# A change to a kernel

A Trainium2 kernel in raw Bass. Each change is traced through the code before it is run; then its result is given, and at the end why.

## The inputs

From the reference program:

~~~python
D_MODEL = 1024
BATCH = 1
SEQ = 256
DEPTH = 1
GRID_W = 64
D_MIX = D_MODEL
HEAD_DIM = 64
N_Q_HEADS = 8
N_KV_HEADS = 2
GQA_GROUP = N_Q_HEADS // N_KV_HEADS
ATTN_W = N_Q_HEADS * HEAD_DIM
KV_W = N_KV_HEADS * HEAD_DIM
LRU_W = D_MIX - ATTN_W
LRU_BLOCKS = 8
LRU_BW = LRU_W // LRU_BLOCKS
LRU_C = 8.0
CONV_W = 4
CONV_PAD_L = 2
ROPE_THETA = 10000.0
ROPE_HALF = HEAD_DIM // 2
Q_BLOCK = 128
N_EXPERTS = 32
TOP_K = 4
D_FF = D_MODEL
SWIGLU_ALPHA = 1.702
SWIGLU_LIMIT = 7.0
MOE_BLOCK = 256
NORM_EPS = 1e-5
IN_W = ATTN_W + 2 * KV_W + 2 * LRU_W
DEPTH_2 = 2
MEM_LEN = 256
N_EVEN = (DEPTH_2 + 1) // 2
N_ODD = DEPTH_2 // 2
EPS = 1e-6
A_HEADS = 4
A_WIDTH = D_MODEL // 2
HEAD_DIM_2 = A_WIDTH // A_HEADS
IDX_HEADS = 16
IDX_DIM = 64
TOPK_MAX = 256
ROPE_THETA_2 = 500000.0
POOL_WINDOWS = (2, 4, 8, 16)
B_WIDTH = D_MODEL - A_WIDTH
POOL_GROUP = B_WIDTH // len(POOL_WINDOWS)
AB_SIZES = (A_WIDTH, A_WIDTH, A_WIDTH, B_WIDTH, IDX_HEADS * IDX_DIM, IDX_HEADS, IDX_DIM)
C_HEADS = 4
def setup_inputs(seed=0):
    out = dict(first_inputs(seed))
    for name, value in second_inputs(seed + 1).items():
        if name != "x":
            out[name + "_2"] = value
    return out
def setup_inputs(seed=0):
    import zlib
    import numpy as np
    out = dict(_drawn_inputs(seed))
    spreads = {}
    factors = {'b_gate': 7.039,
     'b_up': 8.0,
     'b_down': 6.932,
     'norm_cross_2': 8.0,
     'norm_mem_2': 5.876,
     'a_q_norm_2': 8.0,
     'a_k_norm_2': 8.0,
     'conv_b_in_2': 5.544,
     'conv_dw_b_2': 3.117,
     'conv_ln_b_2': 6.406,
     'cross_q_norm_2': 8.0,
     'cross_k_norm_2': 8.0}
    for name, (base, spread) in spreads.items():
        noise = np.random.default_rng([zlib.crc32(name.encode()), seed]).standard_normal(out[name].shape)
        drawn = base * np.exp(spread * noise) if base else spread * noise
        out[name] = __import__('jax').numpy.asarray(drawn.astype(out[name].dtype))
    for name, factor in factors.items():
        out[name] = (out[name] * factor).astype(out[name].dtype)
    return out
~~~

## The kernel

This version passes the check below. Parts that the changes do not touch are left out, as marked.

~~~python
from contextlib import ExitStack
import numpy as np
import concourse.bass as bass
from concourse import mybir
F32 = mybir.dt.float32
I32 = mybir.dt.int32
ALU = mybir.AluOpType
ACT = mybir.ActivationFunctionType
AX = mybir.AxisListType.X
P = 128
T = 256
D = 1024
C = D // P
UNIT = 2048
RING = 12
E = 32
NARROW = 64
WIDE = 128
BLOCKS = T // WIDE
FF2 = 2816
NG = FF2 // 256
TAPS = 31
ROUNDS = 64 // 8
FAR = -3.0e38
TAKEN = -3.4e38
PLAN = [("lru_x", 2), ("q", 2), ("lru_w", 1), ("lru_gate", 2), ("kv", 1), ("cv0", 4), ("ck0", 4),
# ... lines 27 to 31 left out
AT = {}
N_UNITS = 0
# ... lines 34 to 36 left out
HELD = 8
EARLY = AT["w_out"]
assert EARLY % HELD == 0 and RING == 12
MOE_AT = AT["moe"] - EARLY
def slot_of(u):
    return u % HELD if u < EARLY else (u - EARLY) % RING
def loads_of(u):
    if u < EARLY:
        return u // HELD + 1
    return (u - EARLY) // RING + 1 + (EARLY // HELD if slot_of(u) < HELD else 0)
def expert_slot(j):
    return (MOE_AT + j) % RING
def expert_loads(j):
    return loads_of(AT["moe"] + j)
VECS = [("norm1", 8), ("norm2", 8), ("final", 8), ("mix0", 8), ("mix1", 8), ("cross0", 8), ("cross1", 8),
# ... lines 52 to 55 left out
VAT = {}
NV = 0
for _name, _n in VECS:
    VAT[_name] = NV
    NV += _n
TABLES = [("cos1", T), ("sin1", T), ("cos2", T), ("sin2", T), ("cos3", T), ("sin3", T), ("rot1", P),
          ("rot2", P), ("rot3", P), ("ident", P), ("ones", P), ("heads", P), ("before", P), ("iota", T),
          ("far", 2 * T), ("rcount", 64)]
TAT = {}
NT = 0
for _name, _n in TABLES:
    TAT[_name] = NT
    NT += _n
RES = {1: 0, 4: 1, 5: 2, 6: 3, 7: 4, 8: 5}
def ffn_gate_unit(g):
    return 3 * g - 1 if g else 0
class Chain:
    def __init__(self, eng, sem, offset=0):
        self.eng, self.sem, self.offset, self.n = eng, sem, offset, 0
    def mark(self, ins):
        ins.then_inc(self.sem, 1)
        self.n += 1
    def settle(self):
        self.eng.wait_ge(self.sem, self.offset + self.n)
    def link(self, ins):
        self.mark(ins)
        self.settle()
def build(nc, x, mem, stream, vecs, tables, moe_b, b_down, w_router, b_router, mem_kv, out):
    with ExitStack() as ctx:
        def sb(name, shape, dt=F32):
            return ctx.enter_context(nc.sbuf_tensor(name, shape, dt))
        def sem(name):
            return ctx.enter_context(nc.semaphore(name))
        ring = sb("ring", [P, RING, UNIT])
        xT = sb("xT", [P, C, T])
        xn = sb("xn", [P, C, T])
        sq = sb("sq", [P, C, T])
        B = sb("B", [P, 12560])
        vec = sb("vec", [P, NV])
        tab = sb("tab", [P, NT])
        mbias = sb("mbias", [P, E * 16])
        wr = sb("wr", [P, C, E])
        br = sb("br", [P, E])
        tsq = sb("tsq", [P, 2, 512])
        tv = sb("tv", [P, 2, 512])
        prob = sb("prob", [P, 2, 2, T])
        pT = sb("pT", [P, 2, 2, T])
        std = sb("std", [P, 512])
        rinv = sb("rinv", [P, 512])
        small = sb("small", [P, 32])
        mx = sb("mx", [P, 2])
        rs = sb("rs", [P, 2])
        lam3 = sb("lam3", [P, 24])
        m8b = sb("m8b", [P, 2, 8])
        ksum = sb("ksum", [P, 16])
        flag = sb("flag", [P, 1], I32)
        load = sb("load", [P, E], I32)
        PS = [ctx.enter_context(nc.psum_tensor(f"bank{i}", [P, 512], F32)) for i in range(8)]
        def V(name, i=0, n=1):
            return vec[:, VAT[name] + i:VAT[name] + i + n]
        def tb(name):
            return tab[:, TAT[name]:TAT[name] + dict(TABLES)[name]]
        def reg(a, *shape, rows=P):
            n = int(np.prod(shape))
            v = B[0:rows, a:a + n]
            if len(shape) == 2:
                return v.rearrange("p (a b) -> p a b", a=shape[0])
            if len(shape) == 3:
                return v.rearrange("p (a b c) -> p a b c", a=shape[0], b=shape[1])
            return v
        def two(bank):
            return PS[bank][:, :].rearrange("p (a t) -> p a t", a=2)
        def over(ap, n):
            return ap.unsqueeze(1).broadcast_to((P, n, ap.shape[-1]))
        def along(ap, n):
            return ap.unsqueeze(2).broadcast_to((ap.shape[0], ap.shape[1], n))
        lxp = reg(0, 4, 260)
        gtmp = reg(0, 4, T)
# ... lines 134 to 151 left out
        G = reg(7680, 2, E + 1)
# ... lines 153 to 160 left out
        GT = reg(8192, T, rows=E)
# ... lines 162 to 184 left out
        def held(i, a):
            return ring[:, HELD + i, :].rearrange("p (a b) -> p a b", a=a)
# ... lines 187 to 196 left out
        ON_PE = (6, 7)
        NDIAG = 6
        diag = reg(7000, NDIAG, P)
        GATE_BANKS = (4, 5, 6, 7, 0, 1, 4, 5)
# ... lines 201 to 213 left out
            cv_ready k_spilled v_spilled kv_back cq_raw cqsq_ready cqstat_mm cqstd_ready cqn_ready
            f_sig f_h conv_sig hp_ready diag_ready dwc_mm hc_pe hc_dve lnsum_mm lnd_ready lnsq_ready lnvar_mm
            lnstd_ready lnz_ready lnsig_ready yc_ready out_stored""".split()
        S = {n: sem(n) for n in names}
        moe_sem_names = """sel_ready selT_mm selT_ready xs_mm xs_ready y_mm y_ready scat_mm chain chain2 passed
            g_mm g_ready u_mm u_ready tg_mm tu_mm sig_in sig_ready h_ready
            g_mm2 g_ready2 u_mm2 u_ready2 tg_mm2 tu_mm2 sig_in2 sig_ready2 h_ready2""".split()
        M = {n: sem(f"moe_{n}") for n in moe_sem_names}
        ROUND = ("", "2")
        block = ctx.enter_context(nc.Block())
        @block.sync
        def _(sp):
            sp.dma_start(xT[:], x).then_inc(S["x_loaded"], 16)
            for dst, src in ((vec, vecs), (tab, tables)):
                sp.dma_start(dst[:], src).then_inc(S["consts_loaded"], 16)
            for u in range(HELD):
                if u == 4:
                    sp.dma_start(ring[:, HELD, :], mem).then_inc(S["mem_loaded"], 16)
                sp.dma_start(ring[:, u, :], stream[u]).then_inc(landed[u], 16)
            for dst, src in ((wr, w_router), (br, b_router), (mbias, moe_b)):
                sp.dma_start(dst[:], src).then_inc(S["router_loaded"], 16)
            for u in range(HELD, EARLY + RING):
                if slot_of(u) == HELD:
                    sp.wait_ge(S["k_spilled"], 32)
                    sp.wait_ge(S["v_spilled"], 32)
                    sp.wait_ge(S["units_done"], EARLY)
                elif slot_of(u) < HELD:
                    sp.wait_ge(S["units_done"], u - HELD + 1)
                sp.dma_start(ring[:, slot_of(u), :], stream[u]).then_inc(landed[slot_of(u)], 16)
            turns = (N_UNITS - EARLY) // RING
            with sp.Fori(1, turns) as i:
                for s in range(RING):
                    sp.wait_ge(S["units_done"], i * RING + (EARLY + s - RING + 1))
                    sp.dma_start(ring[:, s, :], stream[i * RING + (EARLY + s)]).then_inc(landed[s], 16)
            for u in range(EARLY + turns * RING, N_UNITS):
                sp.wait_ge(S["units_done"], u - RING + 1)
                sp.dma_start(ring[:, slot_of(u), :], stream[u]).then_inc(landed[slot_of(u)], 16)
            for j in range(4):
                sp.wait_ge(S["res_ready"], 4 * 6 + j + 1)
                sp.dma_start(out[:, 2 * j:2 * j + 2, :], xT[:, 2 * j:2 * j + 2, :]).then_inc(S["out_stored"], 16)
            sp.wait_ge(S["out_stored"], 64)
        @block.gpsimd
        def _(pool):
            pool.memset(lxp[:, :, 0:2], 0.0).then_inc(S["pads_ready"], 1)
            pool.memset(lxp[:, :, 258:260], 0.0).then_inc(S["pads_ready"], 1)
            pool.memset(kz[:, :, :], 0.0).then_inc(S["pads_ready"], 1)
            pool.wait_ge(S["cv_ready"], 4)
            pool.dma_start(mem_kv[1], ring[:, HELD + 2, :]).then_inc(S["v_spilled"], 16)
            pool.wait_ge(S["kn_ready"], 2)
            pool.dma_start(mem_kv[0], ring[:, HELD + 1, :]).then_inc(S["k_spilled"], 16)
            pool.wait_ge(S["kn_ready"], 4)
            pool.dma_start(mem_kv[2], ring[:, HELD, :]).then_inc(S["k_spilled"], 16)
            pool.wait_ge(S["cv_ready"], 8)
            pool.dma_start(mem_kv[3], ring[:, HELD + 2, :]).then_inc(S["v_spilled"], 16)
            pool.wait_ge(S["res_ready"], 4)
            pool.dma_start(bd[:, :], b_down).then_inc(S["bd_loaded"], 16)
            pool.memset(G[:, :, E:E + 1], 0.0).then_inc(S["pads_ready"], 1)
            pool.memset(key[:, :, E:E + 1], -1.0)
            pool.memset(key2[:, :, E:E + 1], -1.0).then_inc(S["pads_ready"], 1)
            pool.memset(lg[:, :, E:E + 4], 3.0e38).then_inc(S["pads_ready"], 1)
            pool.wait_ge(S["xmoe_ready"], 4)
            pool.memset(iz[:, :, :], 0.0).then_inc(S["pads_ready"], 1)
            pool.memset(up[:, :, 0:16], 0.0).then_inc(S["pads_ready"], 1)
            pool.wait_ge(S["o_ready"], 12)
            pool.dma_start(ckn[0][:, :, :], mem_kv[0].rearrange("p (a t) -> p a t", a=8)).then_inc(S["kv_back"], 16)
            pool.dma_start(cvt[0][:, :, :], mem_kv[1].rearrange("p (a t) -> p a t", a=2)).then_inc(S["kv_back"], 16)
            pool.wait_ge(S["res_ready"], 4 * 3)
            pool.dma_start(ckn[1][:, :, :], mem_kv[2].rearrange("p (a t) -> p a t", a=8)).then_inc(S["kv_back"], 16)
            pool.dma_start(cvt[1][:, :, :], mem_kv[3].rearrange("p (a t) -> p a t", a=2)).then_inc(S["kv_back"], 16)
            pool.wait_ge(S["res_ready"], 4 * 4)
            pool.memset(hp[:, :, 0:30], 0.0).then_inc(S["pads_ready"], 1)
        @block.tensor
        def _(pe):
            def tile(u, t, n=P):
                return ring[:, slot_of(u), t * P:t * P + n]
            def await_unit(u):
                pe.wait_ge(landed[slot_of(u)], 16 * loads_of(u))
            def stationary(u, dst, rhs, ready=None):
                await_unit(u)
                for m in range(2):
                    for k in range(C):
                        if ready is not None and m == 0:
                            pe.wait_ge(ready[0], ready[1] + k + 1)
                        mm = pe.matmul(dst[:, m, :], tile(u, m * C + k), rhs[:, k, :], start=(k == 0),
                                       stop=(k == C - 1))
                mm.then_inc(S["units_done"], 1)
            def stat_pair(n, j):
                pe.wait_ge(S["sq_ready"], 4 * n + j + 1)
                for c in (2 * j, 2 * j + 1):
                    mm = pe.matmul(PS[4][:, 0:T], tb("ones"), sq[:, c, :], start=(c == 0), stop=(c == C - 1))
                if j == 3:
                    mm.then_inc(S["stat_mm"], 1)
            def output_linear(first, rhs, n, ready=None):
                for j in range(4):
                    stationary(first + j, two(j), rhs, ready if j == 0 else None)
                    if j and n is not None:
                        stat_pair(n, j - 1)
                if n is not None:
                    stat_pair(n, 3)
            def heads(first, count, score, output, fill=None, fill_sum=None):
                def scores(a):
                    if a - first >= 2:
                        pe.wait_ge(S["exp_done"], a - 1)
                    score(a, two(2 + a % 2)).then_inc(S["score_mm"], 1)
                def outputs(a):
                    pe.wait_ge(S["probs_ready"], a + 1)
                    if a >= 2:
                        pe.wait_ge(S["pT_ready"], a - 1)
                    bank = two(6 + a % 2)
                    for kb in range(2):
                        for b in range(2):
                            mm = pe.transpose(bank[:, kb, b * P:(b + 1) * P],
                                              prob[:, a % 2, b, kb * P:(kb + 1) * P], tb("ident"))
                    mm.then_inc(S["pT_mm"], 1)
                    if a + 2 < first + count:
                        scores(a + 2)
                    pe.wait_ge(S["pT_ready"], a + 1)
                    if a >= 2:
                        pe.wait_ge(S["o_ready"], a - 1)
                    if fill_sum:
                        fill_sum(a)
                    output(a, two(4 + a % 2)).then_inc(S["o_mm"], 1)
                scores(first)
                scores(first + 1)
                for a in range(first, first + count):
                    if fill:
                        fill(a)
                    outputs(a)
            pe.wait_ge(S["consts_loaded"], 32)
            for j in range(4):
                stat_pair(0, j)
            stationary(AT["lru_x"], two(0), xn, (S["xn_ready"], 0))
            stationary(AT["lru_x"] + 1, two(1), xn)
            for j in range(4):
                pe.wait_ge(S["msq_ready"], j + 1)
                for c in (2 * j, 2 * j + 1):
                    mm = pe.matmul(PS[7][:, 0:T], tb("ones"), kst[0][:, c, :], start=(c == 0), stop=(c == C - 1))
            mm.then_inc(S["mstat_mm"], 1)
            stationary(AT["q"], two(2), xn)
            stationary(AT["q"] + 1, two(3), xn)
            u = AT["lru_w"]
            await_unit(u)
            pe.wait_ge(S["xc_ready"], 4)
            for n in range(8):
                if n == 3:
# ... lines 359 to 412 left out
            def memory_keys(a):
                l, j = a // 4, a % 4
                if a == 0:
                    pe.wait_ge(S["cv_ready"], 4)
                else:
                    pe.wait_ge(S["ck_raw"], a)
                if a in (5, 6):
                    key_scales(0, a - 5, 1)
                stationary(AT[f"ck{l}"] + j, two(0), memn, (S["memn_ready"], 8) if a == 4 else None)
            def key_scales(l, i, bank):
                pe.wait_ge(S["krec_ready"], l + 1)
                if i or l:
                    pe.wait_ge(S["kn_ready"], 2 * l + (i if l == 0 else 0))
                for h in range(2):
                    for b in range(2):
                        at = 8 * l + 4 * i + 2 * h + b
                        mm = pe.matmul(PS[bank][:, h * T + b * P:h * T + (b + 1) * P],
                                       ksum[:, at:at + 1].broadcast_to((P, P)), tb("ident"), start=True, stop=True)
                mm.then_inc(S["kb_mm"], 1)
            def key_sums(a):
                pe.wait_ge(S["cksq_ready"], a + 1)
                for b in range(2):
                    for c in range(2):
                        pe.matmul(PS[4 + a % 2][:, T + b:T + b + 1], tsq[:, a % 2, c * T + b * P:c * T + (b + 1) * P],
                                  tb("ones")[:, 0:1], start=(c == 0), stop=(c == 1))
            def score1(a, bank):
                pe.wait_ge(S["qn_ready"], 3)
                for b in range(2):
                    mm = pe.matmul(bank[:, b, :], qg[:, a % 4, b * P:(b + 1) * P], kz[:, a // 4, :],
                                   start=True, stop=True)
                return mm
            def output1(a, bank):
                for kb in range(2):
                    mm = pe.matmul(bank[:, 0, :], vt1[:, kb, :], pT[:, a % 2, kb, :], start=(kb == 0),
                                   stop=(kb == 1))
                return mm
# ... lines 449 to 496 left out
            def select_T(n):
                pe.wait_ge(M["sel_ready"], n + 1)
                for tk in range(2):
                    mm = pe.matmul(PS[7][:, tk * P:(tk + 1) * P], selg[:, tk, :], tb("ident"), start=True,
                                   stop=True)
                mm.then_inc(M["selT_mm"], 1)
            def gather(n):
                pe.wait_ge(M["sel_ready"], n + 1)
                for c in range(C):
                    for tk in range(2):
                        mm = pe.matmul(PS[4 + c // 4][:, (c % 4) * WIDE:(c % 4 + 1) * WIDE],
                                       xtok[:, tk, c * P:(c + 1) * P], sel[:, tk, :], start=(tk == 0),
                                       stop=(tk == 1))
                mm.then_inc(M["xs_mm"], 1)
            def await_expert_unit(e, j):
                pe.wait_ge(landed[expert_slot(j)], e * 16 + 16 * expert_loads(j))
            def turn(n, w, kind):
                pe.wait_ge(M[("g_ready", "u_ready")[kind] + ROUND[w]], n + 1)
                for c in range(4):
                    mm = pe.transpose(PS[6 + kind][:, c * P:(c + 1) * P],
                                      (gA, uA)[kind][w][:, c * P:(c + 1) * P], tb("ident"))
                mm.then_inc(M[("tg_mm", "tu_mm")[kind] + ROUND[w]], 1)
# ... lines 519 to 606 left out
            def tokens_of(e):
                return pe.value_load(load[0:1, bass.ds(e, 1)], min_val=0, max_val=T)
# ... lines 609 to 658 left out
            def index_scores(h):
                pe.wait_ge(S["iqn_ready"], 5)
                if h >= 2:
                    pe.wait_ge(S["relu_ready"], h - 1)
                for b in range(2):
                    mm = pe.matmul(two(h % 2)[:, b, :], iqr[:, h // 2, b * P:(b + 1) * P], iz[:, h % 2, :],
                                   start=True, stop=True)
                mm.then_inc(S["iscore_mm"], 1)
# ... lines 667 to 699 left out
            def score2(a, bank):
                pe.wait_ge(S["dqn_ready"], 4)
                h = a - 8
                for b in range(2):
                    mm = pe.matmul(bank[:, b, :], dqk[:, h, b * P:(b + 1) * P], dqk[:, 4 + h, :],
                                   start=True, stop=True)
                return mm
            def output2(a, bank):
                h = a - 8
                for kb in range(2):
                    mm = pe.matmul(bank[:, 0, :], dv[:, kb, h * P:(h + 1) * P], pT[:, a % 2, kb, :],
                                   start=(kb == 0), stop=(kb == 1))
                return mm
# ... lines 713 to 727 left out
                def score(a, bank):
                    h = (a - 12) % 4
                    pe.wait_ge(S["cqn_ready"], 4 * l + 4)
                    for b in range(2):
                        for c in range(2):
                            mm = pe.matmul(bank[:, b, :], cqn[l][:, 2 * h + c, b * P:(b + 1) * P],
                                           ckn[l][:, 2 * h + c, :], start=(c == 0), stop=(c == 1))
                    return mm
                def output(a, bank):
                    h = (a - 12) % 4
                    for c in range(2):
                        for kb in range(2):
                            mm = pe.matmul(bank[:, c, :], cvt[l][:, kb, 256 * h + c * P:256 * h + (c + 1) * P],
                                           pT[:, a % 2, kb, :], start=(kb == 0), stop=(kb == 1))
                    return mm
# ... lines 743 to 745 left out
            def head_sum(p):
                pe.wait_ge(S["cqsq_ready"], p + 1)
                if p:
                    pe.wait_ge(S["cqstd_ready"], p)
                for c in range(2):
                    mm = pe.matmul(PS[5][:, T:2 * T], tb("ones"), tsq[:, p % 2, c * T:(c + 1) * T],
                                   start=(c == 0), stop=(c == 1))
                mm.then_inc(S["cqstat_mm"], 1)
# ... lines 754 to 769 left out
            def down(l, g, at):
                u = at[0]
                at[0] += 1
                await_unit(u)
                pe.wait_ge(S["f_h"], NG * l + g + 1)
                for m in range(C):
                    for kk in range(2):
                        mm = pe.matmul(PS[m // 2][:, (m % 2) * T:(m % 2 + 1) * T], tile(u, kk * C + m),
                                       fh[g % 2][:, kk, :], start=(g == 0 and kk == 0 and m % 2 == 0),
                                       stop=(g == NG - 1 and kk == 1), skip_group_check=True)
                mm.then_inc(S["units_done"], 1)
# ... lines 781 to 793 left out
            for i, c in enumerate((0, 1, 2, 3) + ON_PE + (4, 5)):
                if c in ON_PE:
                    pe.wait_ge(S["hc_pe"], ON_PE.index(c) + 1)
                else:
                    pe.wait_ge(S["hc_dve"], c + 1)
                mm = pe.matmul(PS[0][:, 0:T], tb("ones"), hc[:, c, :], start=(i == 0), stop=(i == C - 1))
            mm.then_inc(S["lnsum_mm"], 1)
            for j in range(4):
                pe.wait_ge(S["lnsq_ready"], j + 1)
                for c in (2 * j, 2 * j + 1):
                    mm = pe.matmul(PS[1][:, 0:T], tb("ones"), sq[:, c, :], start=(c == 0), stop=(c == C - 1))
            mm.then_inc(S["lnvar_mm"], 1)
            output_linear(AT["conv_out"], yc, 7, (S["yc_ready"], 0))
            cross(1)
            ffn(1)
            assert AT["ffn1"] + 3 * NG == N_UNITS
        @block.scalar
        def _(act):
            chain = Chain(act, S["act_chain"])
            def f(out_, in_, fn, **kw):
                return act.activation(out_, in_, fn, **kw)
            def squares(n, j, sem_=None, value=None, src=None):
                if n == 0:
                    act.wait_ge(S["x_loaded"], 16)
                elif n == 3:
                    act.wait_ge(S["xn_ready"], 16 + 2 * j + 2)
                elif n == 2:
                    act.wait_ge(S["xmoe_ready"], j + 1)
                else:
                    act.wait_ge(S["res_ready"], 4 * RES[n] + j + 1)
                f(sq[:, 2 * j:2 * j + 2, :], xT[:, 2 * j:2 * j + 2, :], ACT.Square).then_inc(S["sq_ready"], 1)
            def deviation(n, eps):
                act.wait_ge(S["stat_mm"], n + 1)
                f(std[:, 0:T], PS[4][:, 0:T], ACT.Sqrt, scale=1.0 / D, bias=V(eps)).then_inc(S["std_ready"], 1)
            def norm(n, eps="eps6"):
                for j in range(4):
                    squares(n, j)
                deviation(n, eps)
            def heads(first, count, scale, src, evacuate, fill=None, fill_sum=None):
                def exps(a):
                    act.wait_ge(S["nmax_ready"], a + 1)
                    if a >= 2:
                        act.wait_ge(S["pT_mm"], a - 1)
                        act.wait_ge(S["probs_ready"], a - 1)
                    for b in range(2):
                        e_ = f(prob[:, a % 2, b, :], src(a)[:, b, :], ACT.Exp, scale=scale,
                               bias=small[:, 2 * (a % 2) + b:2 * (a % 2) + b + 1],
                               accum_out=small[:, 4 + 2 * (a % 2) + b:5 + 2 * (a % 2) + b])
                    e_.then_inc(S["exp_done"], 1)
                exps(first)
                for a in range(first, first + count):
                    if a + 1 < first + count:
                        exps(a + 1)
                    if fill:
                        fill(a)
                    act.wait_ge(S["pT_mm"], a + 1)
                    if a >= 2:
                        act.wait_ge(S["o_mm"], a - 1)
                    f(pT[:, a % 2, :, :], two(6 + a % 2), ACT.Copy).then_inc(S["pT_ready"], 1)
                    act.wait_ge(S["o_mm"], a + 1)
                    if fill_sum:
                        fill_sum(a)
                    evacuate(a, two(4 + a % 2)).then_inc(S["o_ready"], 1)
            act.wait_ge(S["consts_loaded"], 32)
            norm(0, "eps5")
            act.wait_ge(S["pads_ready"], 3)
            act.wait_ge(S["lam_exp"], 1)
            chain.mark(f(small[:, 16:24], small[:, 16:24], ACT.Exp))
            act.wait_ge(S["mem_loaded"], 16)
            for j in range(4):
                f(kst[0][:, 2 * j:2 * j + 2, :], memT[:, 2 * j:2 * j + 2, :], ACT.Square).then_inc(S["msq_ready"], 1)
            for j in range(2):
                act.wait_ge(S["units_done"], j + 1)
                f(lxp[:, 2 * j:2 * j + 2, 2:2 + T], two(j), ACT.Copy).then_inc(S["lx_ready"], 1)
            act.wait_ge(S["mstat_mm"], 1)
            f(rmem, PS[7][:, 0:T], ACT.Sqrt, scale=1.0 / D, bias=V("eps6")).then_inc(S["mstd_ready"], 1)
            for j in range(2):
                act.wait_ge(S["units_done"], AT["q"] + j + 1)
                f(tsq[:, j, :], PS[2 + j][:, :], ACT.Square).then_inc(S["qsq_ready"], 1)
                f(qg[:, 2 * j:2 * j + 2, :], two(2 + j), ACT.Identity, scale=V("gq"))\
                    .then_inc(S["qraw_ready"], 1)
            for n in range(8):
# ... lines 876 to 885 left out
            for j in range(2):
                act.wait_ge(S["hstat_mm"], j + 1)
                f(hstd[j], PS[6 + j][:, :], ACT.Sqrt, scale=1.0 / 64, bias=V("eps6")).then_inc(S["hstd_ready"], 1)
            for j in range(2):
                act.wait_ge(S["units_done"], AT["lru_gate"] + j + 1)
# ... lines 891 to 893 left out
            f(vt1[:, :, :], PS[5][:, T:2 * T].rearrange("p (a b) -> p a b", a=2), ACT.Copy)
            f(qg[:, 4, :], PS[5][:, 0:T], ACT.Identity, scale=V("gk")).then_inc(S["vk_ready"], 1)
            act.wait_ge(S["rot_mm"], 3)
            f(hstd[2], PS[4][:, 0:T], ACT.Sqrt, scale=1.0 / 64, bias=V("eps6")).then_inc(S["hstd_ready"], 1)
            act.wait_ge(S["r_ready"], 1)
            act.wait_ge(S["lru_ev"], 8)
# ... lines 900 to 906 left out
            def copy_values(l, i, bank):
                if i < 3:
                    act.wait_ge(S["cv_mm"], 3 * l + i + 1)
                else:
                    act.wait_ge(S["units_done"], AT[f"cv{l}"] + 4)
                if l and i == 0:
                    act.wait_ge(S["v_spilled"], 16)
                f(vst[:, i // 2, 512 * (i % 2):512 * (i % 2) + 512], PS[bank][:, :], ACT.Copy)\
                    .then_inc(S["cv_ready"], 1)
            def key_chunks(a):
                l, j = a // 4, a % 4
                act.wait_ge(S["units_done"], AT[f"ck{l}"] + j + 1)
                if a >= 2:
                    act.wait_ge(S["o_mm"], a - 1)
                if a == 4:
                    act.wait_ge(S["memn_ready"], 16)
                f(tsq[:, a % 2, :], PS[0][:, :], ACT.Square).then_inc(S["cksq_ready"], 1)
                for c in range(2):
                    last = f(kst[l][:, 2 * j + c, :], two(0)[:, c, :], ACT.Identity, scale=V(f"ckg{l}", c))
                last.then_inc(S["ck_raw"], 1)
            def key_deviations(a):
                chain.mark(f(ksum[:, 2 * a:2 * a + 2], PS[4 + a % 2][:, T:T + 2], ACT.Copy))
                if a % 4 == 3:
                    chain.settle()
                    part = ksum[:, 2 * a - 6:2 * a + 2]
                    f(part, part, ACT.Sqrt, scale=1.0 / T, bias=V("eps6")).then_inc(S["kstd_ready"], 1)
            for i in range(4):
                copy_values(0, i, i % 2)
            act.wait_ge(S["m_ready"], 1)
            f(th[:, :, :], th[:, :, :], ACT.Sqrt).then_inc(S["mult_ready"], 1)
            act.wait_ge(S["ginner_ready"], 1)
            f(gtmp[:, :, :], gtmp[:, :, :], ACT.Sigmoid, scale=2.0 * float(np.sqrt(2.0 / np.pi)))\
# ... lines 939 to 943 left out
            act.wait_ge(S["o_ready"], 8)
            f(sq[:, 0:4, :], at1[:, :, :], ACT.Square).then_inc(S["osq_ready"], 1)
            act.wait_ge(S["lru_ready"], 1)
            f(sq[:, 4:8, :], xc[:, :, :], ACT.Square).then_inc(S["osq_ready"], 1)
            act.wait_ge(S["ostat_mm"], 2)
            f(std[:, :], PS[6][:, :], ACT.Sqrt, scale=1.0 / 512, bias=V("eps5")).then_inc(S["ostd_ready"], 1)
            for i, bank in enumerate((0, 2, 5, 7)):
                copy_values(1, i, bank)
# ... lines 952 to 962 left out
            def copy_xs(n):
                act.wait_ge(M["xs_mm"], n + 1)
                for i in range(2):
                    last = f(xs[:, 4 * i:4 * i + 4, :], PS[4 + i][:, :].rearrange("p (c n) -> p c n", c=4),
                             ACT.Copy)
                last.then_inc(M["xs_ready"], 1)
            def selected(n):
                act.wait_ge(M["selT_mm"], n + 1)
                f(selgT, PS[7][:, 0:T], ACT.Copy).then_inc(M["selT_ready"], 1)
            def halves(n, w):
                r_ = ROUND[w]
                for kind in range(2):
                    name, dst = (("g", gA), ("u", uA))[kind]
                    act.wait_ge(M[f"{name}_mm{r_}"], n + 1)
                    f(dst[w], PS[4 + kind][:, :], ACT.Copy).then_inc(M[f"{name}_ready{r_}"], 1)
                act.wait_ge(M["sig_in" + r_], n + 1)
                f(sg, ge, ACT.Sigmoid, scale=1.702).then_inc(M["sig_ready" + r_], 1)
            def act_pass(n, wide):
                selected(n)
# ... lines 982 to 1007 left out
            for j in range(4):
                act.wait_ge(S["moe_mm"], j + 1)
                f(xT[:, 2 * j:2 * j + 2, :], two(j), ACT.Copy).then_inc(S["xmoe_ready"], 1)
            norm(2, "eps5")
            norm(3)
# ... lines 1013 to 1020 left out
            def relu(h):
                act.wait_ge(S["iscore_mm"], h + 1)
                if h >= 2:
                    act.wait_ge(S["relu_used"], h - 1)
                f(rl[h % 2][:, :, :], two(h % 2), ACT.Relu).then_inc(S["relu_ready"], 1)
            for j in range(4):
# ... lines 1027 to 1037 left out
                if j:
                    act.wait_ge(S["dqn_ready"], j)
                f(std[:, :], PS[4][:, :], ACT.Sqrt, scale=1.0 / P, bias=V("eps6")).then_inc(S["dstd_ready"], 1)
            for j in range(2):
                act.wait_ge(S["units_done"], AT["u"] + j + 1)
# ... lines 1043 to 1071 left out
            def ffn(l):
                for g in range(NG):
                    act.wait_ge(S["units_done"], AT[f"ffn{l}"] + ffn_gate_unit(g) + 1)
                    f(fs[g % 2][:, :, :], two(4 + 2 * (g % 2)), ACT.Sigmoid).then_inc(S["f_sig"], 1)
# ... lines 1076 to 1086 left out
            for i, c in enumerate(ON_PE):
# ... lines 1088 to 1093 left out
                act.wait_ge(S["dwc_mm"], (i + 1) * TAPS)
                f(hc[:, c, :], PS[4 + i][:, 0:T], ACT.Identity, bias=V("dw_b", c))\
                    .then_inc(S["hc_pe"], 1)
            for j in range(4):
                act.wait_ge(S["lnd_ready"], j + 1)
                f(sq[:, 2 * j:2 * j + 2, :], hc[:, 2 * j:2 * j + 2, :], ACT.Square).then_inc(S["lnsq_ready"], 1)
            act.wait_ge(S["lnvar_mm"], 1)
            f(std[:, 0:T], PS[1][:, 0:T], ACT.Sqrt, scale=1.0 / D, bias=V("eps6")).then_inc(S["lnstd_ready"], 1)
            for c in range(C):
                act.wait_ge(S["lnz_ready"], c + 1)
                f(sq[:, c, :], hc[:, c, :], ACT.Sigmoid, bias=V("ln_b", c)).then_inc(S["lnsig_ready"], 1)
            norm(7)
            cross(1)
            norm(8)
            ffn(1)
        @block.vector
        def _(dve):
            chain = Chain(dve, S["dve_chain"])
            link, mark, settle = chain.link, chain.mark, chain.settle
            tt, ts, stt = dve.tensor_tensor, dve.tensor_scalar, dve.scalar_tensor_tensor
            def norm(n, gain, dst):
                dve.wait_ge(S["std_ready"], n + 1)
                link(dve.reciprocal(rinv[:, 0:T], std[:, 0:T]))
                for k in range(C):
                    stt(dst[:, k, :], xT[:, k, :], V(gain, k), rinv[:, 0:T], ALU.mult, ALU.mult)\
                        .then_inc(S["xn_ready"], 1)
            def residual(first):
                for j in range(4):
                    dve.wait_ge(S["units_done"], first + j + 1)
                    tt(xT[:, 2 * j:2 * j + 2, :], two(j), xT[:, 2 * j:2 * j + 2, :], ALU.add)\
                        .then_inc(S["res_ready"], 1)
            def heads(first, count, scale, between=None, sparse=False):
                def maxima(a):
                    dve.wait_ge(S["score_mm"], a + 1)
                    bank = two(2 + a % 2)
                    if a - first >= 2:
                        dve.wait_ge(S["exp_done"], a - 1)
                    if a:
                        dve.wait_ge(S["nmax_ready"], a)
                    if sparse:
                        src = tv[:, a % 2, :].rearrange("p (b t) -> p b t", b=2)
                        link(stt(src, bank, scale, pen[:, :, :], ALU.mult, ALU.add))
                        bank = src
                    link(dve.tensor_reduce(mx[:, :], bank, AX, ALU.max))
                    ts(small[:, 2 * (a % 2):2 * (a % 2) + 2], mx[:, :], -1.0 if sparse else -scale, None, ALU.mult)\
                        .then_inc(S["nmax_ready"], 1)
                def divide(a):
                    dve.wait_ge(S["exp_done"], a + 1)
                    if a:
                        dve.wait_ge(S["probs_ready"], a)
                    o = 4 + 2 * (a % 2)
                    link(dve.reciprocal(rs[:, :], small[:, o:o + 2]))
                    tt(prob[:, a % 2, :, :], prob[:, a % 2, :, :], along(rs[:, :], T), ALU.mult)\
                        .then_inc(S["probs_ready"], 1)
                maxima(first)
                for a in range(first, first + count):
                    if a + 1 < first + count:
                        maxima(a + 1)
                    divide(a)
                    if between:
                        between(a)
            dve.wait_ge(S["consts_loaded"], 32)
            ea, rate_n, rate_p = small[:, 16:24], small[:, 8:16], small[:, 24:32]
            link(ts(rate_n, V("lam", 0, 8), -1.0, None, ALU.mult))
            ts(ea, V("lam", 0, 8), 0.0, None, ALU.max)
            link(ts(rate_p, rate_n, 0.0, None, ALU.max))
            link(tt(ea, ea, rate_p, ALU.add))
            ts(ea, ea, -1.0, None, ALU.mult).then_inc(S["lam_exp"], 1)
            norm(0, "norm1", xn)
            dve.wait_ge(S["act_chain"], 1)
            z, z2, ser = lam3[:, 0:8], lam3[:, 8:16], lam3[:, 16:24]
            link(ts(z, ea, 2.0, None, ALU.add))
            link(dve.reciprocal(z, z))
            link(tt(z, z, ea, ALU.mult))
            link(tt(z2, z, z, ALU.mult))
            link(ts(ser, z2, 1.0 / 19, 1.0 / 17, ALU.mult, ALU.add))
            for k in range(15, 0, -2):
                link(tt(ser, ser, z2, ALU.mult))
                link(ts(ser, ser, 1.0 / k, None, ALU.add))
            link(stt(ser, ser, 2.0, z, ALU.mult, ALU.mult))
            link(tt(ser, ser, rate_p, ALU.add))
            ts(rate_n, ser, -8.0, None, ALU.mult)
            ts(rate_p, ser, 8.0, None, ALU.mult).then_inc(S["r_ready"], 1)
            dve.wait_ge(S["pads_ready"], 3)
            for c in range(4):
                dve.wait_ge(S["lx_ready"], c // 2 + 1)
                link(ts(xc[:, c, :], lxp[:, c, 0:T], V("conv_w", 4 * c), V("conv_b", c), ALU.mult, ALU.add))
                for t in range(1, 4):
                    o = stt(xc[:, c, :], lxp[:, c, t:t + T], V("conv_w", 4 * c + t), xc[:, c, :],
                            ALU.mult, ALU.add)
                    if t < 3:
                        link(o)
                o.then_inc(S["xc_ready"], 1)
            def rotated(src, rot, n, dst, cos, sin):
                link(tt(tv[:, 0, 0:n * T].rearrange("p (a t) -> p a t", a=n), src, over(tb(cos), n), ALU.mult))
                link(tt(tv[:, 1, 0:n * T].rearrange("p (a t) -> p a t", a=n), rot, over(tb(sin), n), ALU.mult))
                return tt(dst, tv[:, 0, 0:n * T].rearrange("p (a t) -> p a t", a=n),
                          tv[:, 1, 0:n * T].rearrange("p (a t) -> p a t", a=n), ALU.add)
            dve.wait_ge(S["mstd_ready"], 1)
            link(dve.reciprocal(rmem, rmem))
            def memory(l):
                for k in range(C):
                    stt(memn[:, k, :], memT[:, k, :], V(f"mem{l}", k), rmem, ALU.mult, ALU.mult)\
                        .then_inc(S["memn_ready"], 1)
            dve.wait_ge(S["mem_loaded"], 16)
            memory(0)
            for j in range(2):
                dve.wait_ge(S["rot_mm"], j + 1)
                dve.wait_ge(S["hstd_ready"], j + 1)
                link(dve.reciprocal(rinv[:, :], hstd[j]))
                pair = qg[:, 2 * j:2 * j + 2, :]
                link(rotated(pair, two(2 + j), 2, pair, "cos1", "sin1"))
                tt(pair, pair, rinv[:, :].rearrange("p (a t) -> p a t", a=2), ALU.mult)\
                    .then_inc(S["qn_ready"], 1)
                dve.wait_ge(S["qn_ready"], j + 1)
            dve.wait_ge(S["rot_mm"], 3)
            dve.wait_ge(S["hstd_ready"], 3)
            link(dve.reciprocal(rinv[:, 0:T], hstd[2]))
            link(rotated(qg[:, 4:5, :], PS[4][:, T:2 * T].unsqueeze(1), 1, qg[:, 4:5, :], "cos1", "sin1"))
            mark(tt(kz[0:64, 0, :], qg[0:64, 4, :], rinv[0:64, 0:T], ALU.mult))
            tt(kz[64:128, 1, :], qg[64:128, 4, :], rinv[64:128, 0:T], ALU.mult).then_inc(S["qn_ready"], 1)
            dve.wait_ge(S["lgsq_ready"], 1)
            lg_, x_ = lgate[:, :, :], gtmp[:, :, :]
            link(tt(sq[:, :, :], rr[:, :, :], rr[:, :, :], ALU.mult))
            stt(th[:, :, :], sq[:, :, :], 1.0, th[:, :, :], ALU.add, ALU.mult).then_inc(S["m_ready"], 1)
            link(ts(x_, x_, 0.044715, 1.0, ALU.mult, ALU.add))
            tt(x_, x_, lg_, ALU.mult).then_inc(S["ginner_ready"], 1)
# ... lines 1221 to 1243 left out
            def key_reciprocals(l):
                dve.wait_ge(S["kstd_ready"], l + 1)
                part = ksum[:, 8 * l:8 * l + 8]
                dve.reciprocal(part, part).then_inc(S["krec_ready"], 1)
            def scale_keys(l, i, bank):
                dve.wait_ge(S["kb_mm"], 2 * l + i + 1)
                for h in range(2):
                    c = 4 * i + 2 * h
                    o = tt(kst[l][:, c:c + 2, :], kst[l][:, c:c + 2, :], over(PS[bank][:, h * T:(h + 1) * T], 2),
                           ALU.mult)
                o.then_inc(S["kn_ready"], 1)
# ... lines 1255 to 1317 left out
                def cast(v):
                    return v.rearrange("p (c h n) -> p c h n", c=4, h=1 if wide else 2)
                def spread(v):
                    return v.unsqueeze(3).broadcast_to((P, 4, 1, WIDE) if wide else (P, 4, 2, NARROW))
# ... lines 1322 to 1395 left out
            def add_index(h):
                dve.wait_ge(S["relu_ready"], h + 1)
                for b in range(2):
                    if h == 0:
                        last = ts(sc[:, b, :], rl[0][:, b, :], iw[:, b, 0:1], None, ALU.mult)
                    else:
                        if b == 0:
                            dve.wait_ge(S["relu_used"], h)
                        last = stt(sc[:, b, :], rl[h % 2][:, b, :], iw[:, b, h:h + 1], sc[:, b, :],
                                   ALU.mult, ALU.add)
                last.then_inc(S["relu_used"], 1)
# ... lines 1407 to 1444 left out
            def cross_norms(l):
                for j in range(4):
                    p = 4 * l + j
                    dve.wait_ge(S["cqstd_ready"], p + 1)
                    link(dve.reciprocal(rinv[:, T:2 * T], std[:, T:2 * T]))
                    pair = cqn[l][:, 2 * j:2 * j + 2, :]
                    tt(pair, pair, over(rinv[:, T:2 * T], 2), ALU.mult).then_inc(S["cqn_ready"], 1)
            def cross(l):
                norm(4 + 3 * l, f"cross{l}", xn)
                cross_norms(l)
                heads(12 + 4 * l, 4, 1.0 / 16)
                residual(AT[f"co{l}"])
                norm(5 + 3 * l, f"ffn{l}", xn)
            def ffn(l):
                for g in range(NG):
                    n = NG * l + g
                    dve.wait_ge(S["f_sig"], n + 1)
                    gb, ub = two(4 + 2 * (g % 2)), two(5 + 2 * (g % 2))
                    link(tt(fs[g % 2][:, :, :], gb, fs[g % 2][:, :, :], ALU.mult))
                    dve.wait_ge(S["units_done"], AT[f"ffn{l}"] + ffn_gate_unit(g) + 2)
                    tt(fh[g % 2][:, :, :], ub, fs[g % 2][:, :, :], ALU.mult).then_inc(S["f_h"], 1)
                dve.wait_ge(S["units_done"], AT[f"ffn{l}"] + 3 * NG)
                for j in range(4):
                    tt(xT[:, 2 * j:2 * j + 2, :], two(j), xT[:, 2 * j:2 * j + 2, :], ALU.add)\
                        .then_inc(S["res_ready"], 1)
# ... lines 1470 to 1473 left out
            def gated(j):
                dve.wait_ge(S["conv_sig"], j + 1)
                stt(hp[:, j, 30:30 + T], two(j % 4)[:, 0, :], V("cin_b", j), csg[:, j % 2, :], ALU.add, ALU.mult)\
                    .then_inc(S["hp_ready"], 1)
# ... lines 1478 to 1505 left out
            for j in range(4):
                pair = hc[:, 2 * j:2 * j + 2, :]
                tt(pair, pair, over(rinv[:, 0:T], 2), ALU.subtract).then_inc(S["lnd_ready"], 1)
            dve.wait_ge(S["lnstd_ready"], 1)
            link(dve.reciprocal(rinv[:, 0:T], std[:, 0:T]))
# ... lines 1511 to 1520 left out
def columns(v):
    return v.reshape(-1, P).T
def stationary_units(w):
    n = w.shape[1] // 256
    return w.reshape(C, P, n, 2, P).transpose(2, 1, 3, 0, 4).reshape(n, P, UNIT)
def row_units(w):
    kk = UNIT // w.shape[1]
    n = w.shape[0] // (P * kk)
    return w.reshape(n, kk, P, w.shape[1]).transpose(0, 2, 1, 3).reshape(n, P, UNIT)
def lay_out_stream(a):
    s = np.zeros((N_UNITS, P, UNIT), np.float32)
    def put(name, units):
        s[AT[name]:AT[name] + len(units)] = units
# ... lines 1534 to 1582 left out
    def put(name, m):
        v[:, VAT[name]:VAT[name] + m.shape[1]] = m
# ... lines 1585 to 1606 left out
def rotary(heads_at, half, inv, positions):
    cos, sin, rot = np.ones((P, T), np.float32), np.zeros((P, T), np.float32), np.zeros((P, P), np.float32)
    for start, pos in zip(heads_at, positions):
        ang = inv[:, None].astype(np.float32) * pos[None, :].astype(np.float32)
        for i in range(half):
            lo, hi = start + i, start + half + i
            cos[lo] = cos[hi] = np.cos(ang[i])
            sin[lo] = sin[hi] = np.sin(ang[i])
            rot[hi, lo] = -1.0
            rot[lo, hi] = 1.0
    return cos, sin, rot
def lay_out_tables():
    t = np.zeros((P, NT), np.float32)
    def put(name, m):
        t[:, TAT[name]:TAT[name] + m.shape[1]] = m
# ... lines 1622 to 1644 left out
def token_chunks(m):
    return np.ascontiguousarray(m[0].T.reshape(C, P, T).transpose(1, 0, 2))
def kernel(**inputs):
# ... lines 1648 to 1663 left out
    args = [nc.dram_tensor(f"in_{n}", v.shape, mybir.dt.from_np(v.dtype), kind="ExternalInput").ap()
            for n, v in arrays.items()]
    out = nc.dram_tensor("out_y", (P, C, T), F32, kind="ExternalOutput").ap()
    mem_kv = nc.dram_tensor("mem_kv", (4, P, UNIT), F32, kind="Internal").ap()
# ... lines 1668 to 1672 left out
~~~

## The check

Each version is built for the chip and then run in the instruction-level simulator with its race detector on. The run must end, and the outputs must be finite and agree with the reference within bounds. A version can fail by a data race, a semaphore race, a deadlock, NaN or inf, wrong values, a read of memory that it has not written, or a refusal by the build. The simulator fills memory that was never written with NaN and refuses most reads of bytes that still belong to an earlier tile.

## Change 1, to the kernel above

~~~diff
--- before.py
+++ after.py
@@ -67,6 +67,8 @@
     TAT[_name] = NT
     NT += _n
 RES = {1: 0, 4: 1, 5: 2, 6: 3, 7: 4, 8: 5}
+def stat_bank(n):
+    return 7 if n == 3 else 6
 def ffn_gate_unit(g):
     return 3 * g - 1 if g else 0
 class Chain:
@@ -107,6 +109,7 @@
         rs = sb("rs", [P, 2])
         lam3 = sb("lam3", [P, 24])
         m8b = sb("m8b", [P, 2, 8])
+        nst = sb("nst", [P, 2])
         ksum = sb("ksum", [P, 16])
         flag = sb("flag", [P, 1], I32)
         load = sb("load", [P, E], I32)
@@ -223,10 +226,14 @@
         block = ctx.enter_context(nc.Block())
         @block.sync
         def _(sp):
-            sp.dma_start(xT[:], x).then_inc(S["x_loaded"], 16)
-            for dst, src in ((vec, vecs), (tab, tables)):
-                sp.dma_start(dst[:], src).then_inc(S["consts_loaded"], 16)
+            for dst, src in ((vec, vecs), (xT, x)):
+                sp.dma_start(dst[:], src).then_inc(S["x_loaded"], 16)
+            sp.dma_start(tab[:, TAT["ident"]:TAT["ones"] + P], tables[:, TAT["ident"]:TAT["ones"] + P])\
+                .then_inc(S["x_loaded"], 16)
             for u in range(HELD):
+                if u == 2:
+                    for lo, hi in ((0, TAT["ident"]), (TAT["ones"] + P, NT)):
+                        sp.dma_start(tab[:, lo:hi], tables[:, lo:hi]).then_inc(S["consts_loaded"], 16)
                 if u == 4:
                     sp.dma_start(ring[:, HELD, :], mem).then_inc(S["mem_loaded"], 16)
                 sp.dma_start(ring[:, u, :], stream[u]).then_inc(landed[u], 16)
@@ -300,8 +307,15 @@
             def stat_pair(n, j):
                 pe.wait_ge(S["sq_ready"], 4 * n + j + 1)
                 for c in (2 * j, 2 * j + 1):
-                    mm = pe.matmul(PS[4][:, 0:T], tb("ones"), sq[:, c, :], start=(c == 0), stop=(c == C - 1))
+                    for b in range(2):
+                        mm = pe.matmul(PS[stat_bank(n)][:, b:b + 1], sq[:, c, b * P:(b + 1) * P], tb("ones")[:, 0:1],
+                                       start=(c == b == 0), stop=(c == C - 1), skip_group_check=True)
                 if j == 3:
+                    mm.then_inc(S["stat_mm"], 1)
+                    pe.wait_ge(S["std_ready"], 2 * n + 2)
+                    for b in range(2):
+                        mm = pe.matmul(PS[stat_bank(n)][:, b * P:(b + 1) * P], nst[:, b:b + 1].broadcast_to((P, P)),
+                                       tb("ident"), start=True, stop=True)
                     mm.then_inc(S["stat_mm"], 1)
             def output_linear(first, rhs, n, ready=None):
                 for j in range(4):
@@ -339,10 +353,11 @@
                     if fill:
                         fill(a)
                     outputs(a)
-            pe.wait_ge(S["consts_loaded"], 32)
+            pe.wait_ge(S["x_loaded"], 48)
             for j in range(4):
                 stat_pair(0, j)
             stationary(AT["lru_x"], two(0), xn, (S["xn_ready"], 0))
+            pe.wait_ge(S["consts_loaded"], 32)
             stationary(AT["lru_x"] + 1, two(1), xn)
             for j in range(4):
                 pe.wait_ge(S["msq_ready"], j + 1)
@@ -814,7 +829,7 @@
                 return act.activation(out_, in_, fn, **kw)
             def squares(n, j, sem_=None, value=None, src=None):
                 if n == 0:
-                    act.wait_ge(S["x_loaded"], 16)
+                    act.wait_ge(S["x_loaded"], 48)
                 elif n == 3:
                     act.wait_ge(S["xn_ready"], 16 + 2 * j + 2)
                 elif n == 2:
@@ -823,8 +838,8 @@
                     act.wait_ge(S["res_ready"], 4 * RES[n] + j + 1)
                 f(sq[:, 2 * j:2 * j + 2, :], xT[:, 2 * j:2 * j + 2, :], ACT.Square).then_inc(S["sq_ready"], 1)
             def deviation(n, eps):
-                act.wait_ge(S["stat_mm"], n + 1)
-                f(std[:, 0:T], PS[4][:, 0:T], ACT.Sqrt, scale=1.0 / D, bias=V(eps)).then_inc(S["std_ready"], 1)
+                act.wait_ge(S["stat_mm"], 2 * n + 1)
+                f(nst[:, :], PS[stat_bank(n)][:, 0:2], ACT.Sqrt, scale=1.0 / D, bias=V(eps)).then_inc(S["std_ready"], 1)
             def norm(n, eps="eps6"):
                 for j in range(4):
                     squares(n, j)
@@ -854,7 +869,6 @@
                     if fill_sum:
                         fill_sum(a)
                     evacuate(a, two(4 + a % 2)).then_inc(S["o_ready"], 1)
-            act.wait_ge(S["consts_loaded"], 32)
             norm(0, "eps5")
             act.wait_ge(S["pads_ready"], 3)
             act.wait_ge(S["lam_exp"], 1)
@@ -1112,10 +1126,11 @@
             link, mark, settle = chain.link, chain.mark, chain.settle
             tt, ts, stt = dve.tensor_tensor, dve.tensor_scalar, dve.scalar_tensor_tensor
             def norm(n, gain, dst):
-                dve.wait_ge(S["std_ready"], n + 1)
-                link(dve.reciprocal(rinv[:, 0:T], std[:, 0:T]))
+                dve.wait_ge(S["std_ready"], 2 * n + 1)
+                dve.reciprocal(nst[:, :], nst[:, :]).then_inc(S["std_ready"], 1)
+                dve.wait_ge(S["stat_mm"], 2 * n + 2)
                 for k in range(C):
-                    stt(dst[:, k, :], xT[:, k, :], V(gain, k), rinv[:, 0:T], ALU.mult, ALU.mult)\
+                    stt(dst[:, k, :], xT[:, k, :], V(gain, k), PS[stat_bank(n)][:, 0:T], ALU.mult, ALU.mult)\
                         .then_inc(S["xn_ready"], 1)
             def residual(first):
                 for j in range(4):
@@ -1152,7 +1167,7 @@
                     divide(a)
                     if between:
                         between(a)
-            dve.wait_ge(S["consts_loaded"], 32)
+            dve.wait_ge(S["x_loaded"], 48)
             ea, rate_n, rate_p = small[:, 16:24], small[:, 8:16], small[:, 24:32]
             link(ts(rate_n, V("lam", 0, 8), -1.0, None, ALU.mult))
             ts(ea, V("lam", 0, 8), 0.0, None, ALU.max)
@@ -1191,6 +1206,7 @@
                           tv[:, 1, 0:n * T].rearrange("p (a t) -> p a t", a=n), ALU.add)
             dve.wait_ge(S["mstd_ready"], 1)
             link(dve.reciprocal(rmem, rmem))
+            dve.wait_ge(S["consts_loaded"], 32)
             def memory(l):
                 for k in range(C):
                     stt(memn[:, k, :], memT[:, k, :], V(f"mem{l}", k), rmem, ALU.mult, ALU.mult)\
~~~

### Trace

1. Hunks in order.
- `stat_bank(n)`: bank 7 for n = 3, else bank 6.
- New SBUF tile `nst` [P, 2].
- SP: `vec`, `xT` and the `ident`/`ones` part of `tab` count on `x_loaded`; the two other parts of `tab`, issued at u = 2, count on `consts_loaded`.
- PE `stat_pair`: `sq` becomes the stationary operand, giving two columns in `PS[stat_bank(n)]`; after j = 3 PE waits for `std_ready` 2n+2, spreads `nst` over 256 columns, and increments `stat_mm` again.
- PE start: waits for `x_loaded` 48, and for `consts_loaded` 32 after the first unit.
- ACT: `x_loaded` 48 in `squares(0)`; `deviation` writes `nst`; the `consts_loaded` wait is gone.
- DVE `norm`: reciprocal in place in `nst`, a wait on `stat_mm` 2n+2, and `stt` reads PSUM. The first wait is `x_loaded` 48, with `consts_loaded` 32 moved before `memory(0)`.

2. Does 48 stand for all three early loads? The loop over `(vec, vecs), (xT, x)` adds 16 twice and the table slice adds 16, so 48 is the full sum and needs every increment of each. `TABLES` puts `ident` (P) right before `ones` (P), so `TAT["ident"]:TAT["ones"] + P` is 256 adjacent columns. The other slices, 0 to `TAT["ident"]` and `TAT["ones"] + P` to `NT`, cover the rest. `consts_loaded` reaches 32 only when both land. SP waits for nothing before issuing these, so they always go out.

3. Who reads `tab` or `vec` before its wait? PE before `consts_loaded` uses only `tb("ones")`, `tb("ident")` and ring units. DVE before its moved wait uses `V("lam")`, `V("norm1")`, `V("conv_w")` and `V("conv_b")`, all in `vec`. The first `tb("cos1")` comes in `rotated`, after the new wait. ACT's first `V(eps)` is in `deviation(0)`, after `squares(0)` waited for 48. Printed ACT lines name no `tb`. DVE reads `xT` in `norm(0)` after its own 48. Covered.

4. Sum shape, n = 0. `matmul(PS[6][:, b:b+1], sq[:, c, b*P:(b+1)*P], ones[:, 0:1])`: K = 128 channels, M = 128 tokens, N = 1, so token b·128+m lands on partition m, column b. `start=(c == b == 0)` is true only at c = 0, b = 0. It clears the whole bank's bits, so c = 0, b = 1 finds column 1 clear and overwrites. The PSUM page of the Trainium skill states that a write without the first flag overwrites where the bit is clear, and that bits are kept per column. For c = 1..7 both columns accumulate; no other group opens in that bank between, as `output_linear` places `two(0)` to `two(3)`.

5. Spread shape. lhsT is `nst[:, b:b+1].broadcast_to((P, P))`, rhs is `ident`, so out[m, n] = nst[n, b]: each partition gets token b·128+n's value. The second `start=True` (b = 1) clears bits of the bank but leaves the data of b = 0, which DVE may read. `key_scales` already uses this operand form with `ksum`. Operands are SBUF in, PSUM out: legal. DVE `stt` has one PSUM tensor, the `xT` tensor in SBUF, and a pointer scalar; the limit of one PSUM tensor input holds.

6. Semaphore counts. n = 0: PE makes `stat_mm` 1, ACT makes `std_ready` 1, DVE reciprocal makes 2, PE makes `stat_mm` 2. n = 3: `stat_mm` 7, `std_ready` 7, 8, `stat_mm` 8. n = 8: 17, 17, 18, 18. ACT and DVE both increment `std_ready`, but DVE only after waiting for 2n+1, and ACT's next increment follows PE's `stat_mm` 2n+3, issued after PE waited for 2n+2. No wait can be met by a different order.

7. `nst` lifetimes. ACT writes, DVE waits for 2n+1 and rewrites, PE waits for 2n+2 and reads. ACT's next write needs `stat_mm` 2n+3, a later PE matmul. PE matmuls complete in order, so the read is over. The first reader always follows a write, so no unwritten bytes are met. DVE never reads `nst` after its reciprocal, so no same-engine read follows that write without a wait.

8. Does the new PE wait make a cycle? n = 0: DVE needs only the loads and its own chain before `norm(0)`. n in `output_linear`: `stat_pair(n, 3)` comes after all four `stationary` calls, so DVE `residual` can finish and reach its `norm`. n = 2 then 3: ACT runs `norm(2)`, then `squares(3, j)` on `xn_ready` 16+2j+2, fed by DVE's `norm(2)`, which needs only `stat_mm` 6. No cycle in the printed order. Lines after 1470 and the select code are left out.

9. Is bank 6 quiet while DVE reads it? n = 0: PE's next bank 6 writes, the gates (`GATE_BANKS`) and then the head statistics (`PS[6 + j]` read by ACT), come after `stationary(..., (S["xn_ready"], 0))` has waited for `xn_ready` 8, hence after the last `stt`. The memory statistic uses bank 7. n = 2: DVE still reads bank 6 for late chunks while PE sums n = 3 for early chunks; those go to bank 7, which is what `stat_bank` separates. With one bank these would collide.

10. Bank 6 before the sums. n = 1: ACT's `Sqrt` of `PS[6]` signals `ostd_ready` ahead of the output linear, and `sq_ready` comes later still through `res_ready`. For heads, PE waits `pT_ready` a+1 after each transpose, so ACT's reads of banks 6 and 7 are over. For n = 6, ffn g = 9 used banks 6 and 7; `down` waits `f_h`, incremented after DVE's reads of both. For n = 7, the convolution uses banks 0 to 5, not bank 6.

11. After norms 4 to 8, PE turns first to projections or ffn gates (g = 1 is the first on bank 6) that consume `xn`, and its next bank 6 writes come behind the first of them. Their calls are left out in `cross`, `ffn` and the convolution. The router and token transposes after norm 1 lie in left-out lines too: transposes starting per chunk into bank 6 would collide, but nothing printed shows that.

12. What did the removed `link` protect? It ordered `rinv` before `stt`; now the wait on `stat_mm` does. `xT` after `residual` stays ordered through `res_ready`, ACT's squares, and `std_ready`. Other `rinv` and `std` users printed write their own values first. The tile adds 8 bytes per partition; the SBUF total cannot be formed, with `VECS` partly left out.

13. Weighing: no printed line yields a fault. The riskiest new access is DVE's eight PSUM reads in `norm`, held apart from later bank 6 writes by `xn_ready` and, for n = 3, by `return 7 if n == 3 else 6`. The remaining doubt is a bank conflict in unseen router code. The forecast is a pass.

Verdict before the run: it passes the check (chance of passing: 77 in 100).

### Result

The version passed the check.

## Why change 1 passed

A near version failed with a data race:

~~~text
PsumBankConflict: PSUM bank conflict (core 0): PE WRITE(bank6) and the earlier DVE READ(bank6) both use PSUM bank 6, partitions 0-31, and nothing orders them: the earlier instruction is DVE instruction #601 and engine PE is only synchronized with DVE instructions through #595.
[cut]
~~~

From that version to this one:

~~~diff
--- before.py
+++ after.py
@@ -68,4 +68,6 @@
     NT += _n
 RES = {1: 0, 4: 1, 5: 2, 6: 3, 7: 4, 8: 5}
+def stat_bank(n):
+    return 7 if n == 3 else 6
 def ffn_gate_unit(g):
     return 3 * g - 1 if g else 0
@@ -307,5 +309,5 @@
                 for c in (2 * j, 2 * j + 1):
                     for b in range(2):
-                        mm = pe.matmul(PS[6][:, b:b + 1], sq[:, c, b * P:(b + 1) * P], tb("ones")[:, 0:1],
+                        mm = pe.matmul(PS[stat_bank(n)][:, b:b + 1], sq[:, c, b * P:(b + 1) * P], tb("ones")[:, 0:1],
                                        start=(c == b == 0), stop=(c == C - 1), skip_group_check=True)
                 if j == 3:
@@ -313,5 +315,5 @@
                     pe.wait_ge(S["std_ready"], 2 * n + 2)
                     for b in range(2):
-                        mm = pe.matmul(PS[6][:, b * P:(b + 1) * P], nst[:, b:b + 1].broadcast_to((P, P)),
+                        mm = pe.matmul(PS[stat_bank(n)][:, b * P:(b + 1) * P], nst[:, b:b + 1].broadcast_to((P, P)),
                                        tb("ident"), start=True, stop=True)
                     mm.then_inc(S["stat_mm"], 1)
@@ -838,5 +840,5 @@
             def deviation(n, eps):
                 act.wait_ge(S["stat_mm"], 2 * n + 1)
-                f(nst[:, :], PS[6][:, 0:2], ACT.Sqrt, scale=1.0 / D, bias=V(eps)).then_inc(S["std_ready"], 1)
+                f(nst[:, :], PS[stat_bank(n)][:, 0:2], ACT.Sqrt, scale=1.0 / D, bias=V(eps)).then_inc(S["std_ready"], 1)
             def norm(n, eps="eps6"):
                 for j in range(4):
@@ -1129,5 +1131,5 @@
                 dve.wait_ge(S["stat_mm"], 2 * n + 2)
                 for k in range(C):
-                    stt(dst[:, k, :], xT[:, k, :], V(gain, k), PS[6][:, 0:T], ALU.mult, ALU.mult)\
+                    stt(dst[:, k, :], xT[:, k, :], V(gain, k), PS[stat_bank(n)][:, 0:T], ALU.mult, ALU.mult)\
                         .then_inc(S["xn_ready"], 1)
             def residual(first):
~~~

The fragile place is the handover from norm 2 to norm 3. DVE's `norm` now reads its scale from PSUM in eight `stt` instructions, each incrementing `xn_ready`. ACT's `squares(3, j)` waits only for `xn_ready` 16+2j+2, so 18 for j = 0: two of norm 2's eight reads are done. PE's `stat_pair(3, 0)` then follows on `sq_ready` 13 and writes the sums of norm 3 while up to six reads of norm 2's bank may still run.

`return 7 if n == 3 else 6` sends those sums to bank 7, so the overlap falls on different banks.

The near version named `PS[6]` in all four places. Its message names a PE write of bank 6 and an earlier DVE read, instruction #601, with PE synchronized only through #595. The gap of six equals eight reads less the two that the wait for 18 covers; the message does not name the lines, so norm 2's last `stt` against norm 3's first sum is the likely pair.

The deciding rule is in the message and in the PSUM page of the Trainium skill: two engines must not use one bank and partition quadrant at once, even at different columns. Before this change the scale came from `rinv` in SBUF, so DVE's `stt` reads in `norm` touched no bank.

On a chip. No chip run of this version is shown, and a pass in the simulator leaves that open.

The trace in hindsight. Step 9 decided it: it found the early sums of norm 3 and said "With one bank these would collide", which the near version's run shows. The counts in step 6 hold, "n = 8: 17, 17, 18, 18" included. Steps 8 and 11 left doubts resting on lines left out: the select code, the convolution, `cross`, `ffn` and the router. The pass settles these for the simulator: no cycle and no unordered use of bank 6 or 7 was reported.

To carry over. When a per-norm operand moves from SBUF to PSUM, check whether the next norm's sums may start after only some of the reads, as `squares(3, j)` allows here, and whether they write the same bank.
